# A change to a kernel

A Trainium2 kernel in Tile for eight cores. Each change is traced through the code before it is run; then its result is given, and at the end why.

## The inputs

From the reference program:

~~~python
D_MODEL = 1024
BATCH = 1
SEQ = 512
DEPTH = 1
D_RNN = 1344
LRU_BLOCKS = 4
LRU_BLOCK_W = D_RNN // LRU_BLOCKS
CONV_W = 4
LRU_C = 8.0
N_HEADS = 16
HEAD_DIM = 64
N_KV_GROUPS = 4
HEADS_PER_GROUP = N_HEADS // N_KV_GROUPS
CMP_BLOCK = 32
CMP_STRIDE = 16
SEL_BLOCK = 64
N_SELECT = 16
WINDOW = 512
PHI_HIDDEN = 256
Q_BLOCK = 32
SEL_FORCED = 1e4
NEG_INF = -1e30
REL_BUCKETS = 32
REL_MAX_DIST = 128
D_FF = 4 * D_MODEL
NORM_EPS = 1e-6
Q_W = N_HEADS * HEAD_DIM
KV_W = N_KV_GROUPS * HEAD_DIM
SPLIT_SIZES = (D_RNN, D_RNN, Q_W, KV_W, KV_W, KV_W, KV_W, KV_W, KV_W, 3 * N_HEADS, D_MODEL, D_MODEL)
D_IN = 2 * D_RNN + Q_W + 6 * KV_W + 3 * N_HEADS + 2 * D_MODEL
kernel_name = "hybrid_rglru_nsa_sqrelu"
~~~

The reference program's inputs, by name, type and shape, before any split over the cores:

~~~text
x: bfloat16 [1, 512, 1024]
norm_mix: bfloat16 [1, 1024]
w_in: bfloat16 [1, 1024, 7344]
conv_w: bfloat16 [1, 4, 1344]
conv_b: bfloat16 [1, 1344]
gate_a_w: bfloat16 [1, 4, 336, 336]
gate_a_b: bfloat16 [1, 4, 336]
gate_x_w: bfloat16 [1, 4, 336, 336]
gate_x_b: bfloat16 [1, 4, 336]
lru_lambda: bfloat16 [1, 1344]
phi_k_pe: bfloat16 [1, 32, 64]
phi_k_w1: bfloat16 [1, 2048, 256]
phi_k_w2: bfloat16 [1, 256, 64]
phi_v_pe: bfloat16 [1, 32, 64]
phi_v_w1: bfloat16 [1, 2048, 256]
phi_v_w2: bfloat16 [1, 256, 64]
q_norm: bfloat16 [1, 64]
kc_norm: bfloat16 [1, 64]
ks_norm: bfloat16 [1, 64]
kw_norm: bfloat16 [1, 64]
rel_bias: bfloat16 [32, 16]
proj_a: bfloat16 [1, 1344, 1024]
proj_b: bfloat16 [1, 1024, 1024]
w_out: bfloat16 [1, 1024, 1024]
norm_mlp: bfloat16 [1, 1024]
w_mlp_in: bfloat16 [1, 1024, 4096]
w_mlp_out: bfloat16 [1, 4096, 1024]
~~~

## The kernel

This version passes the check below.

~~~python
import math
import numpy as np
import ml_dtypes
from concourse import mybir, bass
ALL = [list(range(8))]
AF = mybir.ActivationFunctionType
OP = mybir.AluOpType
AX = mybir.AxisListType
BF = mybir.dt.bfloat16
F32 = mybir.dt.float32
M8 = ("core_a", "core_b", "hbm")
M4 = ("core_a", "core_b")
T = 512
D = 1024
NB = 32
EPS = 1e-6
NEG = -1e30
def input_shard_spec():
    return {
        "conv_w": (None, None, M4),
        "conv_b": (None, M4),
        "gate_a_w": (None, M4, None, "hbm"),
        "gate_a_b": (None, M4, "hbm"),
        "gate_x_w": (None, M4, None, "hbm"),
        "gate_x_b": (None, M4, "hbm"),
        "lru_lambda": (None, M8),
        "phi_k_pe": (None, "hbm", None),
        "phi_v_pe": (None, "hbm", None),
        "phi_k_w1": (None, "hbm", None),
        "phi_v_w1": (None, "hbm", None),
        "rel_bias": (None, M8),
        "proj_a": (None, None, M8),
        "proj_b": (None, None, M8),
        "w_out": (None, None, M8),
        "w_mlp_in": (None, None, M8),
        "w_mlp_out": (None, M8, None),
    }
def _bucket_onehot():
    dist = 511 - np.arange(1024)
    d = np.maximum(dist, 0)
    df = np.maximum(d.astype(np.float32), np.float32(1.0))
    large = 16 + (np.log(df / np.float32(16)) / np.float32(math.log(8.0)) * np.float32(16)).astype(np.int32)
    large = np.minimum(large, 31)
    b = np.where(d < 16, d, large)
    oh = np.zeros((33, 1024), np.float32)
    for i in range(1024):
        if dist[i] >= 0:
            oh[b[i], i] = 1.0
        else:
            oh[32, i] = 1.0
    return oh
def _consts():
    ident = np.eye(128, dtype=np.float32)
    anti = ident[::-1].copy()
    sel = np.zeros((128, 16), np.float32)
    for r in range(8):
        for a in range(16):
            sel[r * 16 + a, a] = 1.0
    c = np.concatenate([ident, anti, sel, np.ones((128, 16), np.float32)], axis=1)
    return c.astype(ml_dtypes.bfloat16)
def _selection():
    s = np.zeros((2, 336, 184), np.float32)
    for h in range(2):
        for c in range(168):
            s[h, h * 168 + c, 16 + c] = 1.0
    return s.astype(ml_dtypes.bfloat16)
def kernel(tc, ins, outs):
    nc = tc.nc
    from contextlib import ExitStack
    with ExitStack() as es:
        cp = es.enter_context(tc.sbuf_pool(name="cp", bufs=1))
        wk = es.enter_context(tc.sbuf_pool(name="wk", bufs=2))
        ps = es.enter_context(tc.psum_pool(name="ps", bufs=4))
        pt = es.enter_context(tc.psum_pool(name="pt", bufs=2))
        pss = es.enter_context(tc.psum_pool(name="pss", bufs=2))
        es.enter_context(nc.allow_low_precision("bf16 intermediates"))
        dr = es.enter_context(tc.tile_pool(name="dr", bufs=1, space=bass.MemoryType.DRAM))
        xT = cp.tile([128, 8, 8, 64], BF, name="xT")
        hg = cp.tile([128, 8, 128], F32, name="hg")
        yaA = cp.tile([128, 8, T], BF, name="yaA")
        yaB = cp.tile([40, 8, T], BF, name="yaB")
        ybg = [cp.tile([128, 8, 128], BF, name=f"ybg{i}") for i in range(4)]
        mgg = [cp.tile([128, 8, 128], BF, name=f"mgg{i}") for i in range(4)]
        hT = [cp.tile([128, 8, 128], BF, name=f"hT{i}") for i in range(4)]
        rcv = [cp.tile([128, D], BF, name=f"rcv{i}") for i in range(4)]
        res = [cp.tile([128, D], BF, name=f"res{i}") for i in range(4)]
        ex = dict(xT=xT, hg=hg, yaA=yaA, yaB=yaB, ybg=ybg, mgg=mgg, hT=hT, rcv=rcv, res=res)
        so = []
        for v in ex.values():
            so += [t[:] for t in (v if isinstance(v, list) else [v])]
        with tc.collective(replica_groups=ALL, shared_outs=so, sems=26) as col:
            _body(tc, nc, ins, outs, cp, wk, ps, pt, pss, dr, col, ex)
def _body(tc, nc, ins, outs, cp, wk, ps, pt, pss, dr, col, ex):
    ep = cp
    WHY = "core index is in range(8)"
    sems = iter(col.sems)
    def send(dst, src, how="R p f -> S p R f", **kw):
        s = next(sems)
        args = kw or dict(repeat=how)
        inc = col.remote_dma_broadcast_einops(dst, src, remote_sem=s, **args)
        col.wait_inc(s, inc, acquire=[dst])
    pid = nc.sync.partition_id()
    grp = nc.sync.snap(pid // 2, min_val=0, max_val=3)
    hf = nc.s_assert_within(nc.sync.snap(pid - grp * 2), 0, 1, skip_runtime_bounds_check_because=WHY)
    vpid = nc.vector.partition_id()
    vgrp = nc.vector.snap(vpid // 2, min_val=0, max_val=3)
    vhf = nc.s_assert_within(nc.vector.snap(vpid - vgrp * 2), 0, 1, skip_runtime_bounds_check_because=WHY)
    S = nc.sync.dma_start
    A = nc.scalar.dma_start
    K2 = ["xown", "junk", "xn", "oh", "tbl", "bp", "tr0", "tr1", "xo", "scb"]
    K1 = ["xc0", "xc1", "xc2", "ti0", "ti1", "th0", "th1", "v0", "v1", "hh0", "hh1", "xl"]
    W8 = ["wr", "pw1", "w1", "w2"]
    def tl(name, shape, dt=BF):
        for tag, names, n in (("k2", K2, 11), ("k1", K1, 16), ("w8", W8, 2)):
            if name in names:
                return wk.tile(shape, dt, name=name, tag=tag, bufs=n)
        return cp.tile(shape, dt, name=name)
    def mm(shape=(128, 512), dt=F32, name="mm"):
        return ps.tile(list(shape), dt, name=name, tag="mm")
    def flat(name):
        a = ins[name]
        return a[tuple(slice(None) for _ in a.shape)].flatten()
    wv = ins["w_in"].rearrange("l (k p) c -> p (l k) c", p=128)
    wkv = ins["w_in"][:, :, 3712:5248].rearrange("l (k p) (j g c) -> p (l k) j g c", p=128, j=6, g=4)
    cst = tl("cst", [128, 288])
    R1 = tl("R1", [8, 128])
    R1b = tl("R1b", [8, 128])
    R2 = tl("R2", [4, 128])
    R3 = tl("R3", [5, 336])
    R4 = tl("R4", [3, 184])
    pe = tl("pe", [16, 128])
    rb = tl("rb", [33, 2])
    oh = tl("oh", [33, 1024])
    nc.gpsimd.memset(R4[:, 0:16], 0.0)
    nc.gpsimd.memset(rb[32:33, :], NEG)
    A(out=cst[:], in_=nc.inline_tensor(_consts(), name="cst_tab")[:, :])
    A(out=R1[:], in_=flat("norm_mix").rearrange("(k p) -> k p", p=128))
    A(out=rb[0:32, :], in_=ins["rel_bias"][:, :])
    A(out=oh[:], in_=nc.inline_tensor(_bucket_onehot().astype(ml_dtypes.bfloat16), name="oh_tab")[:, :])
    G = nc.gpsimd.dma_start
    G(out=R3[0:4, :], in_=ins["conv_w"][0])
    G(out=R3[4:5, :], in_=ins["conv_b"][:, :])
    G(out=R4[0:1, 16:184], in_=ins["lru_lambda"][:, :])
    G(out=R4[1:2, 16:184], in_=ins["gate_a_b"][0])
    G(out=R4[2:3, 16:184], in_=ins["gate_x_b"][0])
    ident, anti, sel, ones = cst[:, 0:128], cst[:, 128:256], cst[:, 256:272], cst[:, 272:288]
    xown = tl("xown", [64, D])
    wr = tl("wr", [128, 8, 504])
    wt = tl("wt", [128, 8, 390])
    wc = tl("wc", [128, 8, 128])
    gw = tl("gw", [128, 3, 3, 184])
    pw1 = tl("pw1", [128, 16, 256])
    pw2 = tl("pw2", [128, 2, 2, 64])
    wg = tl("wg", [128, 8, 256])
    xo = tl("xo", [128, 4, 128])
    paA = tl("paA", [128, 8, 128])
    paB = tl("paB", [40, 8, 128])
    pbw = tl("pbw", [128, 8, 128])
    wo = tl("wo", [128, 8, 128])
    w1 = tl("w1", [128, 8, 512])
    w2 = tl("w2", [128, 4, 1024])
    nc.gpsimd.memset(gw[:, :, 0:2, 0:16], 0.0)
    with tc.manual_schedule(engines={mybir.EngineType.SP}):
        S(out=xown[:], in_=ins["x"][0, bass.ds(pid * 64, 64), :])
        for k in range(2):
            S(out=wr[:, k * 4:k * 4 + 4, 0:336], in_=wv[:, k * 4:k * 4 + 4, bass.ds(grp * 336, 336)])
        S(out=wr[:, :, 336:504], in_=wv[:, :, bass.ds(pid * 168 + 1344, 168)])
        S(out=R1b[:], in_=flat("norm_mlp").rearrange("(k p) -> k p", p=128))
        for j, nm in enumerate(["q_norm", "ks_norm", "kw_norm", "kc_norm"]):
            S(out=R2[j:j + 1, 0:64], in_=ins[nm][:, :])
        S(out=pe[:, 0:64], in_=ins["phi_k_pe"][0])
        S(out=pe[:, 64:128], in_=ins["phi_v_pe"][0])
    tbl = tl("tbl", [2, 1024])
    for c in range(2):
        p = mm()
        nc.tensor.matmul(p[0:2, :], lhsT=rb[:], rhs=oh[:, c * 512:(c + 1) * 512], start=True, stop=True)
        nc.vector.tensor_scalar(tbl[:, c * 512:(c + 1) * 512], p[0:2, :], -1.0, None, OP.mult)
    tbd = dr.tile([2, 1024], BF, name="tbd")
    nc.gpsimd.dma_start(out=tbd[:], in_=tbl[:])
    tbase = tbd[:]
    bp = tl("bp", [128, 2, 512])
    with nc.allow_non_contiguous_dma("toeplitz tables"):
        for h in range(2):
            nc.gpsimd.dma_start(out=bp[:, h, :], in_=bass.AP(tbase.tensor, tbase.offset + h * 1024, [[1, 128], [1, 512]]))
    epst = tl("epst", [128, 4], F32)
    nc.vector.memset(epst[:], -0.5)
    junk = tl("junk", [64, D])
    ss = tl("ss", [64, 1], F32)
    rs = tl("rs", [64, 1], F32)
    xn = tl("xn", [64, D])
    xl = tl("xl", [128, 8, 64])
    sv = tl("sv", [128, 64], F32)
    pv = pt.tile([128, 64], BF, name="pv", tag="tp")
    nc.tensor.transpose(pv[:, 0:8], R1[:], ident[0:8, 0:8])
    nc.vector.tensor_copy(sv[:, 0:8], pv[:, 0:8])
    gmf, gmlpf = sv[:, 0:8], sv[:, 8:16]
    nc.scalar.activation(junk[:], xown[:], AF.Square, accum_out=ss[:])
    nc.vector.tensor_scalar(ss[:], ss[:], 1.0 / D, EPS, OP.mult, OP.add)
    nc.gpsimd.tensor_tensor(rs[:], ss[:], epst[0:64, 0:1], OP.pow)
    nc.vector.tensor_scalar(xn[:], xown[:], rs[:], None, OP.mult)
    tpx = pt.tile([128, 8, 64], BF, name="tpx", tag="tp")
    for k in range(8):
        nc.tensor.transpose(tpx[:, k, :], xn[:, k * 128:(k + 1) * 128], ident[0:64, 0:64])
    lastx = None
    for q in range(2):
        ks_ = slice(q * 4, q * 4 + 4)
        lastx = nc.vector.tensor_tensor(xl[:, ks_, :], tpx[:, ks_, :], gmf[:, ks_].unsqueeze(2).to_broadcast([128, 4, 64]), OP.mult)
        send(xT[:, :, ks_, :] if False else ex["xT"][:, :, ks_, :], xl[:, ks_, :], "R p k t -> S p R k t")
    xT = ex["xT"]
    with tc.manual_schedule(engines={mybir.EngineType.SP}):
        d0 = S(out=wt[:, :, 0:128], in_=wv[:, :, bass.ds(pid * 128 + 2688, 128)])
        tc.add_manual_dep(d0.ins, lastx.ins.name, mybir.DependencyInfo(mybir.DependencyClass.Sync, mybir.DependencyReason.DATA), reason="x gather first")
        wtv = wt[:, :, 128:384].rearrange("p k (j b c) -> p k b j c", j=2, b=2)
        for b in range(2):
            for j in range(2):
                S(out=wtv[:, :, b, j, :], in_=wkv[:, :, 2 + 2 * b + j, bass.ds(grp, 1), :].rearrange("p k g c -> p k (g c)"))
        S(out=wt[:, :, 384:390], in_=wv[:, :, bass.ds(pid * 6 + 5248, 6)])
        for j, nm in enumerate(["gate_a_w", "gate_x_w"]):
            w = ins[nm][0, 0]
            S(out=gw[:, 0:2, j, 16:184], in_=w[0:256, :].rearrange("(k p) c -> p k c", p=128))
            S(out=gw[0:80, 2, j, 16:184], in_=w[256:336, :])
        stab = nc.inline_tensor(_selection().reshape(672, 184), name="sel_tab")
        S(out=gw[:, 0:2, 2, :], in_=stab[bass.ds(hf * 336, 256), :].rearrange("(k p) c -> p k c", p=128))
        S(out=gw[0:80, 2, 2, :], in_=stab[bass.ds(hf * 336 + 256, 80), :])
        for j in range(2):
            S(out=wc[:, :, j * 64:j * 64 + 64], in_=wkv[:, :, j, bass.ds(grp, 1), :].rearrange("p k g c -> p k (g c)"))
        S(out=pw1[0:64], in_=ins["phi_k_w1"][0].rearrange("(p d) j -> d p j", d=64))
        S(out=pw1[64:128], in_=ins["phi_v_w1"][0].rearrange("(p d) j -> d p j", d=64))
        S(out=pw2[:, 0], in_=ins["phi_k_w2"][0].rearrange("(k p) d -> p k d", p=128))
        S(out=pw2[:, 1], in_=ins["phi_v_w2"][0].rearrange("(k p) d -> p k d", p=128))
        S(out=wg[:, :, 0:128], in_=wv[:, :, bass.ds(pid * 128 + 5296, 128)])
        S(out=wg[:, :, 128:256], in_=wv[:, :, bass.ds(pid * 128 + 6320, 128)])
        S(out=xo[:], in_=ins["x"].rearrange("b (n p) d -> p (b n) d", p=128)[:, :, bass.ds(pid * 128, 128)])
        pav = ins["proj_a"][0].rearrange("(r c) d -> c r d", r=8)
        S(out=paA[:], in_=pav[40:168])
        S(out=paB[:], in_=pav[0:40])
        S(out=pbw[:], in_=ins["proj_b"][0].rearrange("(k p) d -> p k d", p=128))
        S(out=wo[:], in_=ins["w_out"][0].rearrange("(k p) d -> p k d", p=128))
        S(out=w1[:], in_=ins["w_mlp_in"][0].rearrange("(k p) d -> p k d", p=128))
        S(out=w2[:], in_=ins["w_mlp_out"][0].rearrange("(k p) d -> p k d", p=128))
    with tc.issue_after(lastx.ins):
        nc.vector.tensor_copy(R2[:, 64:128], R2[:, 0:64])
        pv2 = pt.tile([128, 64], BF, name="pv2", tag="tp")
        nc.tensor.transpose(pv2[:, 48:56], R1b[:], ident[0:8, 0:8])
        nc.tensor.transpose(pv2[:, 0:4], R2[:], ident[0:4, 0:4])
        for t in range(3):
            np_ = 128 if t < 2 else 80
            nc.tensor.transpose(pv2[0:np_, 8 + t * 8:8 + t * 8 + 5], R3[:, t * 128:t * 128 + np_], ident[0:5, 0:5])
        nc.tensor.transpose(pv2[:, 32:35], R4[:, 56:184], ident[0:3, 0:3])
        nc.tensor.transpose(pv2[0:56, 40:43], R4[:, 0:56], ident[0:3, 0:3])
        nc.vector.tensor_copy(sv[:, 8:16], pv2[:, 48:56])
        gnf = tl("gnf", [128, 4], F32)
        nc.vector.tensor_copy(gnf[:], pv2[:, 0:4])
        nc.vector.tensor_scalar(gnf[:, 0:1], gnf[:, 0:1], -0.125, None, OP.mult)
        cwf = tl("cwf", [128, 3, 8], F32)
        nc.vector.tensor_copy(cwf[:, 0:2, 0:5], pv2[:, 8:24].rearrange("p (a b) -> p a b", a=2)[:, :, 0:5])
        nc.vector.tensor_copy(cwf[0:80, 2, 0:5], pv2[0:80, 24:29])
        vf = tl("vf", [128, 2, 3], F32)
        nc.gpsimd.memset(vf[:, 1, :], 0.0)
        nc.vector.tensor_copy(vf[:, 0, :], pv2[:, 32:35])
        nc.vector.tensor_copy(vf[0:56, 1, :], pv2[0:56, 40:43])
        lam = vf[:, :, 0]
        hb = tl("hb", [128, 2, 2], F32)
        nc.vector.tensor_scalar(hb[:], vf[:, :, 1:3], 0.5, None, OP.mult)
        ab = tl("ab", [128, 2], F32)
        nc.scalar.activation(ab[:], lam, AF.Abs)
        nc.scalar.activation(ab[:], ab[:], AF.Exp, scale=-1.0)
        nc.scalar.activation(ab[:], ab[:], AF.Ln, bias=1.0)
        cc_ = tl("cc_", [128, 2], F32)
        nc.vector.tensor_scalar(cc_[:], lam, -1.0, 0.0, OP.mult, OP.max)
        nc.vector.tensor_tensor(cc_[:], cc_[:], ab[:], OP.add)
        nc.vector.tensor_scalar(cc_[:], cc_[:], -4.0, None, OP.mult)
    def p8(p):
        return p.rearrange("p (r t) -> p r t", r=8)
    us = []
    for j, (lo, hi) in enumerate([(0, 128), (128, 256), (256, 376), (376, 504)]):
        p = mm()
        for k in range(8):
            nc.tensor.matmul(p8(p[0:hi - lo, :]), lhsT=wr[:, k, lo:hi], rhs=xT[:, :, k, :], start=(k == 0), stop=(k == 7))
        if j < 3:
            np_ = 128 if j < 2 else 80
            u = tl(f"u{j}", [128, T + 4])
            nc.gpsimd.memset(u[:, 0:4], 0.0)
            nc.scalar.copy(u[0:np_, 4:], p[0:np_, :])
            t = wk.tile([128, T], F32, name="cvt", tag="k2", bufs=11)
            nc.scalar.activation(t[0:np_], p[0:np_, :], AF.Identity, bias=cwf[0:np_, j, 4:5], scale=cwf[0:np_, j, 3:4])
            xc = tl(f"xc{j}", [128, T])
            eng = nc.vector
            for tap in (2, 1, 0):
                dst = xc if tap == 0 else t
                eng.scalar_tensor_tensor(dst[0:np_], u[0:np_, 1 + tap:1 + tap + T], cwf[0:np_, j, tap:tap + 1], t[0:np_], OP.mult, OP.add)
            us.append((xc, np_))
            if j == 2:
                ugB = tl("ugB", [56, T])
                nc.scalar.activation(ugB[:], p[64:120, :], AF.Gelu_apprx_tanh)
        else:
            ugA = tl("ugA", [128, T])
            nc.scalar.activation(ugA[:], p[:], AF.Gelu_apprx_tanh)
    tiny = tl("tiny", [1, 2], F32)
    nc.scalar.activation(tiny[:], ugA[0:1, 0:2], AF.Exp)
    Bw = tl("Bw", [128, 2, 512])
    Bc = tl("Bc", [128, 2, 4, 31])
    nc.gpsimd.memset(Bc[:], -NEG)
    for h in range(2):
        p = mm()
        nc.tensor.matmul(p[:], lhsT=anti, rhs=bp[:, h, :], start=True, stop=True)
        nc.scalar.copy(Bw[:, h, :], p[:])
        for i in range(4):
            n = 7 + 8 * i
            o = 415 - 128 * i
            nc.gpsimd.tensor_copy(Bc[:, h, i, 0:n], Bw[:, h, o:o + 16 * (n - 1) + 1:16])
    qT = tl("qT", [128, T])
    kT = tl("kT", [128, 2, T])
    vv = tl("vv", [128, 4, 128])
    gt = tl("gt", [128, 4, 2, 3], F32)
    for n in range(4):
        p = mm()
        for k in range(8):
            for z in range(2):
                nc.tensor.matmul(p[64 * z:64 * z + 64, 0:390], lhsT=xT[:, 2 * n + z, k, :], rhs=wt[:, k, :], start=(k == 0), stop=(k == 7))
        sq = wk.tile([128, 4, 64], F32, name="sq")
        nc.scalar.activation(sq[:].rearrange("p a b -> p (a b)"), p[:, 0:256], AF.Square)
        s4 = wk.tile([128, 4], F32, name="s4")
        nc.vector.tensor_reduce(s4[:], sq[:], axis=AX.X, op=OP.add)
        nc.vector.tensor_scalar(s4[:], s4[:], 1.0 / 64, EPS, OP.mult, OP.add)
        r4 = wk.tile([128, 4], F32, name="r4")
        nc.gpsimd.tensor_tensor(r4[:], s4[:], epst[:], OP.pow)
        qn = wk.tile([128, 3, 128], BF, name="qn")
        nc.vector.tensor_tensor(qn[:, 0, :].rearrange("p (a b) -> p a b", a=2), p[:, 0:128].rearrange("p (a b) -> p a b", a=2),
                                r4[:, 0:2].unsqueeze(2).to_broadcast([128, 2, 64]), OP.mult)
        for d in range(2):
            nc.vector.tensor_tensor(qn[:, 1:3, d * 64:d * 64 + 64], p[:, 128:256].rearrange("p (a b) -> p a b", a=2),
                                    r4[:, 2:4].unsqueeze(2).to_broadcast([128, 2, 64]), OP.mult)
        nc.scalar.copy(vv[:, n, :], p[:, 256:384])
        nc.scalar.activation(gt[:, n].rearrange("p a b -> p (a b)"), p[:, 384:390], AF.Tanh, scale=0.5)
        tp = pt.tile([128, 3, 128], BF, name="tpq", tag="tp")
        for j in range(3):
            nc.tensor.transpose(tp[:, j, :], qn[:, j, :], ident)
        cs = slice(n * 128, (n + 1) * 128)
        nc.scalar.mul(qT[:, cs], tp[:, 0, :], gnf[:, 0:1])
        nc.vector.tensor_scalar(kT[:, 0, cs], tp[:, 1, :], gnf[:, 1:2], None, OP.mult)
        nc.vector.tensor_scalar(kT[:, 1, cs], tp[:, 2, :], gnf[:, 2:3], None, OP.mult)
    nc.vector.tensor_scalar(gt[:], gt[:], 0.5, 0.5, OP.mult, OP.add)
    p = mm()
    for k in range(8):
        nc.tensor.matmul(p8(p[:]), lhsT=wc[:, k, :], rhs=xT[:, :, k, :], start=(k == 0), stop=(k == 7))
    kcx = tl("kcx", [128, 16, 32])
    nc.vector.tensor_copy(kcx[:, :, 0:31], p[:, bass.ds(vhf * 16, 496)].rearrange("p (n b) -> p b n", b=16))
    pp = pt.tile([128, 16], BF, name="pp", tag="tp")
    nc.tensor.transpose(pp[:, 0:16], pe[:], ident[0:16, 0:16])
    nc.scalar.copy(kcx[:, :, 31:32].rearrange("p b n -> p (b n)"), pp[:, 0:16])
    hp = tl("hp", [128, 2, 2, 32], F32)
    pk = [mm(name=f"phk{i}") for i in range(2)]
    for m in range(2):
        for b in range(16):
            for s in range(2):
                lw = pw1[64 * s:64 * s + 64, b, m * 128:(m + 1) * 128]
                nc.tensor.matmul(pk[s][:, m * 32:m * 32 + 32], lhsT=lw, rhs=kcx[64 * s:64 * s + 64, b, :], start=(b == 0), stop=(b == 15))
    for s in range(2):
        nc.scalar.copy(hp[:, :, s, :], pk[s][:, 0:64].rearrange("p (m n) -> p m n", m=2))
    hg = ex["hg"]
    send(hg[:], hp[:].rearrange("p a b c -> p (a b c)"))
    def gates(p, typs, lo, hi):
        for k in range(3):
            xc, kp = us[k]
            for typ, base in typs:
                nc.tensor.matmul(p[base:base + hi - lo, :], lhsT=gw[0:kp, k, typ, lo:hi], rhs=xc[0:kp, :], start=(k == 0), stop=(k == 2))
    st = []
    for j, (np_, lo, hi) in enumerate([(128, 56, 184), (56, 0, 56)]):
        c1 = cc_[0:np_, j:j + 1]
        pr = mm()
        if j == 0:
            gates(pr, [(0, 0)], lo, hi)
            pi = mm()
            gates(pi, [(1, 0)], lo, hi)
            pi_ = pi[:]
        else:
            gates(pr, [(0, 0), (1, 64)], lo, hi)
            pi_ = pr[64:120, :]
        tr = tl(f"tr{j}", [128, T], F32)
        nc.scalar.activation(tr[0:np_], pr[0:np_], AF.Tanh, bias=hb[0:np_, j, 0:1], scale=0.5)
        ti = tl(f"ti{j}", [128, T])
        nc.scalar.activation(ti[0:np_], pi_, AF.Tanh, bias=hb[0:np_, j, 1:2], scale=0.5)
        th = tl(f"th{j}", [128, T])
        nc.scalar.activation(th[0:np_], tr[0:np_], AF.Tanh, bias=c1, scale=c1)
        px = mm()
        gates(px, [(2, 0)], lo, hi)
        v = tl(f"v{j}", [128, T])
        nc.vector.scalar_tensor_tensor(v[0:np_], ti[0:np_], 1.0, px[0:np_], OP.add, OP.mult)
        st.append((tr, v, th, c1))
    m2 = wk.tile([128, 2, T], BF, name="m2", tag="k2", bufs=11)
    nc.gpsimd.memset(m2[:, 1, :], 0.0)
    aa = []
    def rnn1():
        for j, np_ in enumerate([128, 56]):
            tr, v, th, c1 = st[j]
            a = tl(f"a{j}", [128, T], F32)
            nc.scalar.activation(a[0:np_], tr[0:np_], AF.Exp, bias=c1, scale=c1)
            m = m2[0:np_, j, :]
            nc.vector.tensor_tensor(m, a[0:np_], a[0:np_], OP.mult)
            nc.vector.scalar_tensor_tensor(m, m, 1.0, th[0:np_], OP.add, OP.mult)
            aa.append(a)
        nc.scalar.activation(m2[:], m2[:], AF.Sqrt, scale=-0.25)
        nc.vector.memset(m2[:, :, 0:1], 0.5)
    def rnn2():
        yab = []
        for j, np_ in enumerate([128, 56]):
            tr, v, th, c1 = st[j]
            a = aa[j]
            eng = nc.vector if j == 0 else nc.gpsimd
            eng.tensor_tensor(v[0:np_], v[0:np_], m2[0:np_, j, :], OP.mult)
            hh = tl(f"hh{j}", [128, T])
            nc.vector.tensor_tensor_scan(hh[0:np_], a[0:np_], v[0:np_], 0.0, OP.mult, OP.add)
            y = tl(f"ya{j}", [128, T])
            lasty = eng.tensor_tensor(y[0:np_], hh[0:np_], (ugA if j == 0 else ugB)[0:np_], OP.mult)
            if j == 0:
                with tc.issue_after(lasty.ins):
                    for k in range(8):
                        nc.vector.tensor_scalar(w1[:, k, :], w1[:, k, :], gmlpf[:, k:k + 1], None, OP.mult)
            yab.append(y)
        send(ex["yaA"][:], yab[0][:])
        send(ex["yaB"][:], yab[1][16:56, :])
    yb = [tl(f"yb{i}", [128, 128]) for i in range(4)]
    Pst = {}
    def sm(i):
        w = (i + 1) * 128
        lt = wk.tile([128, 2, 2], F32, name="lt", bufs=4)
        for b in range(2):
            for h in range(2):
                sp = pss.tile([128, 512], F32, name="sp", tag="s")
                nc.tensor.matmul(sp[:, 0:w], lhsT=qT[64 * h:64 * h + 64, i * 128:(i + 1) * 128], rhs=kT[64 * h:64 * h + 64, b, 0:w], start=True, stop=True)
                sb = wk.tile([128, 512], F32, name="sb", tag="k2", bufs=11)
                mx = wk.tile([128, 1], F32, name="mx", bufs=4)
                nc.vector.tensor_tensor_reduce(sb[:, 0:w], sp[:, 0:w], Bw[:, h, 512 - w:512], 1.0, 3e38, OP.add, OP.min, mx[:])
                P = wk.tile([128, 512], BF, name="P", tag="k1", bufs=16)
                nc.scalar.activation(P[:, 0:w], sb[:, 0:w], AF.Exp, bias=mx[:], scale=-1.0, accum_out=lt[:, h, b:b + 1])
                Pst[i, h, b] = P
        nc.vector.reciprocal(lt[:], lt[:])
        nc.vector.tensor_tensor(lt[:], lt[:], gt[:, i, :, 1:3], OP.mult)
        for h in range(2):
            for b in range(2):
                P = Pst[i, h, b]
                nc.vector.tensor_scalar(P[:, 0:w], P[:, 0:w], lt[:, h, b:b + 1], None, OP.mult)
    def pv(i):
        w = (i + 1) * 128
        op = mm(name="op")
        for h in range(2):
            tpp = pt.tile([128, 2, 512], BF, name="tpp", tag="tp")
            for b in range(2):
                for j in range(i + 1):
                    nc.tensor.transpose(tpp[:, b, j * 128:(j + 1) * 128], Pst[i, h, b][:, j * 128:(j + 1) * 128], ident)
            PT = wk.tile([128, 2, 512], BF, name="PT", tag="k2", bufs=11)
            if h == 0:
                nc.vector.tensor_copy(PT[:, :, 0:w], tpp[:, :, 0:w])
            else:
                nc.scalar.copy(PT[:, :, 0:w], tpp[:, :, 0:w])
            po = op[64 * h:64 * h + 64, 0:128]
            nc.tensor.matmul(po, lhsT=vc[:], rhs=pcT[:, h * 4 + i, :], start=True, stop=False)
            for b in range(2):
                for j in range(i + 1):
                    nc.tensor.matmul(po, lhsT=vv[:, j, b * 64:(b + 1) * 64], rhs=PT[:, b, j * 128:(j + 1) * 128], start=False, stop=(b == 1 and j == i))
        nc.vector.tensor_copy(yb[i][:], op[:, 0:128])
    def s_yb(i):
        send(ex["ybg"][i][:], yb[i][:])
    ma = tl("ma", [128, T], F32)
    yaA, yaB = ex["yaA"], ex["yaB"]
    def proj_a():
        pa = mm(name="pa")
        for r in range(8):
            nc.tensor.matmul(pa[:], lhsT=paA[:, r, :], rhs=yaA[:, r, :], start=(r == 0), stop=False)
        for r in range(8):
            nc.tensor.matmul(pa[:], lhsT=paB[:, r, :], rhs=yaB[:, r, :], start=False, stop=(r == 7))
        nc.vector.scalar_tensor_tensor(ma[:], sg[:, 0, :], 1.0, pa[:], OP.add, OP.mult)
    def s_mg(i):
        cs = slice(i * 128, (i + 1) * 128)
        pb = mm(name="pb")
        for k in range(8):
            nc.tensor.matmul(pb[:, 0:128], lhsT=pbw[:, k, :], rhs=ex["ybg"][i][:, k, :], start=(k == 0), stop=(k == 7))
        mb = wk.tile([128, 128], F32, name="mb")
        nc.vector.scalar_tensor_tensor(mb[:], sg[:, 1, cs], 1.0, pb[:, 0:128], OP.add, OP.mult)
        mg = wk.tile([128, 128], BF, name="mg", bufs=4)
        nc.vector.tensor_tensor(mg[:], ma[:, cs], mb[:], OP.add)
        send(ex["mgg"][i][:], mg[:])
    def s_h(i):
        cs = slice(i * 128, (i + 1) * 128)
        ph = mm(name="ph")
        for k in range(8):
            nc.tensor.matmul(ph[:, 0:128], lhsT=wo[:, k, :], rhs=ex["mgg"][i][:, k, :], start=(k == 0), stop=(k == 7))
        ho = wk.tile([128, 128], BF, name="ho", bufs=4)
        nc.vector.scalar_tensor_tensor(ho[:], ph[:, 0:128], 0.5, xoT[:, cs], OP.mult, OP.add)
        send(ex["hT"][i][:], ho[:])
    def s_a(i):
        h = ex["hT"][i]
        p = mm()
        for m in range(4):
            for k in range(8):
                nc.tensor.matmul(p[:, m * 128:(m + 1) * 128], lhsT=w1[:, k, m * 128:(m + 1) * 128], rhs=h[:, k, :], start=(k == 0), stop=(k == 7))
        hq = wk.tile([128, 8, 128], BF, name="hq", tag="k2", bufs=11)
        nc.vector.tensor_tensor(hq[:], h[:], h[:], OP.mult)
        rl = wk.tile([128, 512], BF, name="rl", tag="k1", bufs=16)
        nc.scalar.activation(rl[:], p[:], AF.Relu)
        z2 = wk.tile([128, 4, 128], BF, name="z2", tag="k1", bufs=16)
        nc.vector.tensor_tensor(z2[:].rearrange("p a b -> p (a b)"), rl[:], rl[:], OP.mult)
        pn = pss.tile([128, 1], F32, name="pn", tag="s")
        for k in range(8):
            nc.tensor.matmul(pn[:], lhsT=hq[:, k, :], rhs=ones[:, 0:1], start=(k == 0), stop=(k == 7))
        r2 = wk.tile([128, 1], F32, name="r2")
        nc.vector.tensor_scalar(r2[:], pn[:], 1.0 / D, EPS, OP.mult, OP.add)
        nc.vector.reciprocal(r2[:], r2[:])
        part = wk.tile([128, D], BF, name="part", bufs=3)
        for q in range(2):
            p = mm()
            for k in range(4):
                nc.tensor.matmul(p[:], lhsT=z2[:, k, :], rhs=w2[:, k, q * 512:(q + 1) * 512], start=(k == 0), stop=(k == 3))
            if q == 0:
                nc.vector.tensor_scalar(part[:, 0:512], p[:], r2[:], None, OP.mult)
            else:
                nc.scalar.mul(part[:, 512:1024], p[:], r2[:])
        send(ex["rcv"][i][:], part[:], rearrange="R (S a) f -> S (R a) f", sizes={"a": 16})
    def s_f(i):
        r = ex["rcv"][i]
        pf = mm(name="pf")
        for k in range(8):
            nc.tensor.matmul(pf[:, k * 16:(k + 1) * 16], lhsT=r[:, k * 128:(k + 1) * 128], rhs=sel, start=True, stop=True)
        ft = wk.tile([128, 8, 16], BF, name="ft")
        nc.vector.tensor_tensor(ft[:], pf[:, 0:128].rearrange("p (k a) -> p k a", k=8), ex["hT"][i][:, :, bass.ds(vpid * 16, 16)], OP.add)
        tf = pt.tile([128, 128], BF, name="tf", tag="tp")
        nc.tensor.transpose(tf[:], ft[:].rearrange("p k a -> p (k a)"), ident)
        fin = wk.tile([128, 128], BF, name="fin", bufs=4)
        nc.vector.tensor_copy(fin[:], tf[:])
        send(ex["res"][i][:], fin[:], repeat="R (k t) d -> S (R t) (k d)", sizes={"k": 8})
        nc.sync.dma_start(out=outs[0][0, i * 128:(i + 1) * 128, :], in_=ex["res"][i][:])
    rnn1()
    sm(0)
    sg = tl("sg", [128, 2, T])
    for j in range(2):
        p = mm()
        for k in range(8):
            nc.tensor.matmul(p8(p[:]), lhsT=wg[:, k, j * 128:(j + 1) * 128], rhs=xT[:, :, k, :], start=(k == 0), stop=(k == 7))
        nc.scalar.activation(sg[:, j, :], p[:], AF.Tanh, scale=0.5)
    xoT = tl("xoT", [128, T])
    tpx2 = pt.tile([128, T], BF, name="tpx2", tag="tp")
    for n in range(4):
        nc.tensor.transpose(tpx2[:, n * 128:(n + 1) * 128], xo[:, n, :], ident)
    nc.scalar.copy(xoT[:], tpx2[:])
    rnn2()
    sm(1)
    hs = tl("hs", [128, 2, 2, 32], F32)
    hsf = hs[:].rearrange("p a b c -> p (a b c)")
    nc.vector.tensor_copy(hsf, hg[:, bass.ds(vgrp * 2, 1), :].rearrange("p a f -> p (a f)"))
    nc.vector.tensor_tensor(hsf, hsf, hg[:, bass.ds(vgrp * 2 + 1, 1), :].rearrange("p a f -> p (a f)"), OP.add)
    hx = tl("hx", [128, 2, 2, 31], F32)
    nc.vector.tensor_tensor(hx[:].rearrange("p a b c -> p (a b) c"), hs[:, :, :, 0:31].rearrange("p a b c -> p (a b) c"),
                            hs[:, :, :, 31:32].rearrange("p a b c -> p (a b) c").to_broadcast([128, 4, 31]), OP.add)
    g1 = tl("g1", [128, 2, 2, 31], F32)
    nc.vector.tensor_tensor(g1[:], hx[:], hx[:], OP.mult)
    nc.vector.tensor_scalar(g1[:], g1[:], 0.044715, 1.0, OP.mult, OP.add)
    nc.vector.tensor_tensor(g1[:], g1[:], hx[:], OP.mult)
    nc.vector.tensor_scalar(g1[:], g1[:], -40.0, None, OP.max)
    nc.scalar.activation(g1[:], g1[:], AF.Exp, scale=-2.0 * math.sqrt(2.0 / math.pi))
    nc.vector.tensor_scalar(g1[:], g1[:], 1.0, None, OP.add)
    nc.vector.reciprocal(g1[:], g1[:])
    hgl = tl("hgl", [128, 2, 2, 31])
    nc.vector.tensor_tensor(hgl[:], g1[:], hx[:], OP.mult)
    pc = mm()
    for s in range(2):
        for m in range(2):
            nc.tensor.matmul(pc[0:31, s * 64:(s + 1) * 64], lhsT=hgl[:, m, s, :], rhs=pw2[:, s, m, :], start=(m == 0), stop=(m == 1))
    vc = tl("vc", [31, 64])
    nc.scalar.copy(vc[:], pc[0:31, 64:128])
    kcn = tl("kcn", [31, 2, 64])
    kj = tl("kj", [31, 64], F32)
    kss = tl("kss", [31, 1], F32)
    nc.scalar.activation(kj[:], pc[0:31, 0:64], AF.Square, accum_out=kss[:])
    nc.vector.tensor_scalar(kss[:], kss[:], 1.0 / 64, EPS, OP.mult, OP.add)
    krs = tl("krs", [31, 1], F32)
    nc.gpsimd.tensor_tensor(krs[:], kss[:], epst[0:31, 0:1], OP.pow)
    for j in range(2):
        nc.vector.tensor_scalar(kcn[:, j, :], pc[0:31, 0:64], krs[:], None, OP.mult)
    tpk = pt.tile([128, 32], BF, name="tpk", tag="tp")
    nc.tensor.transpose(tpk[:, 0:31], kcn[:].rearrange("p a b -> p (a b)"), ident[0:31, 0:31])
    kcT = tl("kcT", [128, 31])
    nc.vector.tensor_scalar(kcT[:], tpk[:, 0:31], gnf[:, 3:4], None, OP.mult)
    scp = [mm(name="sc") for _ in range(2)]
    for h in range(2):
        for i in range(4):
            o = i * 31
            nc.tensor.matmul(scp[h][:, o:o + 31], lhsT=qT[64 * h:64 * h + 64, i * 128:(i + 1) * 128], rhs=kcT[64 * h:64 * h + 64, :], start=True, stop=True)
    scb = tl("scb", [128, 8, 31], F32)
    for h in range(2):
        nc.vector.tensor_tensor(scb[:, h * 4:h * 4 + 4, :], scp[h][:, 0:124].rearrange("p (a b) -> p a b", a=4), Bc[:, h], OP.add)
    cm = tl("cm", [128, 8], F32)
    nc.vector.tensor_reduce(cm[:], scb[:], axis=AX.X, op=OP.min)
    nc.vector.tensor_scalar(cm[:], cm[:], 1e29, None, OP.min)
    nc.vector.tensor_tensor(scb[:], scb[:], cm[:].unsqueeze(2).to_broadcast([128, 8, 31]), OP.subtract)
    nc.scalar.activation(scb[:], scb[:], AF.Exp, scale=-1.0)
    cl = tl("cl", [128, 8], F32)
    nc.vector.tensor_reduce(cl[:], scb[:], axis=AX.X, op=OP.add)
    nc.vector.tensor_scalar(cl[:], cl[:], 1e-30, None, OP.max)
    nc.vector.reciprocal(cl[:], cl[:])
    for h in range(2):
        nc.vector.tensor_tensor(cl[:, h * 4:h * 4 + 4], cl[:, h * 4:h * 4 + 4], gt[:, :, h, 0], OP.mult)
    pcb = tl("pcb", [128, 8, 31])
    nc.vector.tensor_tensor(pcb[:], scb[:], cl[:].unsqueeze(2).to_broadcast([128, 8, 31]), OP.mult)
    pcT = tl("pcT", [31, 8, 128])
    tpc = pt.tile([31, 8, 128], BF, name="tpc", tag="tp")
    for j in range(8):
        nc.tensor.transpose(tpc[:, j, :], pcb[:, j, :], ident)
    nc.scalar.copy(pcT[:], tpc[:])
    pv(0); s_yb(0); pv(1); s_yb(1); sm(2)
    proj_a(); s_mg(0); pv(2); s_yb(2); sm(3); s_h(0); s_mg(1); pv(3); s_yb(3)
    s_a(0); s_h(1); s_mg(2); s_f(0); s_a(1); s_h(2); s_mg(3); s_f(1)
    s_a(2); s_h(3); s_f(2); s_a(3); s_f(3)
~~~

## The check

Each version is built for the chip and then run in the instruction-level simulator with its race detector on. The run must end, and the outputs must be finite and agree with the reference within bounds. A version can fail by a data race, a semaphore race, a deadlock, NaN or inf, wrong values, a read of memory that it has not written, or a refusal by the build. The simulator fills memory that was never written with NaN and refuses most reads of bytes that still belong to an earlier tile. Tile gives a tile its slot at its first write; tiles of one tag take their slots in the order in which the code first writes them, while other ready work may be reordered; a deadlock over slots is found when the kernel is built.

## Change 1, to the kernel above

~~~diff
--- before.py
+++ after.py
@@ -182,8 +182,6 @@
     with nc.allow_non_contiguous_dma("toeplitz tables"):
         for h in range(2):
             nc.gpsimd.dma_start(out=bp[:, h, :], in_=bass.AP(tbase.tensor, tbase.offset + h * 1024, [[1, 128], [1, 512]]))
-    epst = tl("epst", [128, 4], F32)
-    nc.vector.memset(epst[:], -0.5)
     junk = tl("junk", [64, D])
     ss = tl("ss", [64, 1], F32)
     rs = tl("rs", [64, 1], F32)
@@ -195,9 +193,8 @@
     nc.vector.tensor_copy(sv[:, 0:8], pv[:, 0:8])
     gmf, gmlpf = sv[:, 0:8], sv[:, 8:16]
     nc.scalar.activation(junk[:], xown[:], AF.Square, accum_out=ss[:])
-    nc.vector.tensor_scalar(ss[:], ss[:], 1.0 / D, EPS, OP.mult, OP.add)
-    nc.gpsimd.tensor_tensor(rs[:], ss[:], epst[0:64, 0:1], OP.pow)
-    nc.vector.tensor_scalar(xn[:], xown[:], rs[:], None, OP.mult)
+    nc.gpsimd.tensor_scalar(rs[:], ss[:], D * EPS, -0.5, OP.add, OP.pow)
+    nc.vector.tensor_scalar(xn[:], xown[:], rs[:], math.sqrt(D), OP.mult, OP.mult)
     tpx = pt.tile([128, 8, 64], BF, name="tpx", tag="tp")
     for k in range(8):
         nc.tensor.transpose(tpx[:, k, :], xn[:, k * 128:(k + 1) * 128], ident[0:64, 0:64])
@@ -251,7 +248,8 @@
         nc.vector.tensor_copy(sv[:, 8:16], pv2[:, 48:56])
         gnf = tl("gnf", [128, 4], F32)
         nc.vector.tensor_copy(gnf[:], pv2[:, 0:4])
-        nc.vector.tensor_scalar(gnf[:, 0:1], gnf[:, 0:1], -0.125, None, OP.mult)
+        nc.vector.tensor_scalar(gnf[:, 0:1], gnf[:, 0:1], -1.0, None, OP.mult)
+        nc.vector.tensor_scalar(gnf[:, 1:4], gnf[:, 1:4], 8.0, None, OP.mult)
         cwf = tl("cwf", [128, 3, 8], F32)
         nc.vector.tensor_copy(cwf[:, 0:2, 0:5], pv2[:, 8:24].rearrange("p (a b) -> p a b", a=2)[:, :, 0:5])
         nc.vector.tensor_copy(cwf[0:80, 2, 0:5], pv2[0:80, 24:29])
@@ -314,17 +312,16 @@
     vv = tl("vv", [128, 4, 128])
     gt = tl("gt", [128, 4, 2, 3], F32)
     for n in range(4):
-        p = mm()
+        p = pss.tile([128, 512], F32, name="pq", tag="s")
         for k in range(8):
             for z in range(2):
                 nc.tensor.matmul(p[64 * z:64 * z + 64, 0:390], lhsT=xT[:, 2 * n + z, k, :], rhs=wt[:, k, :], start=(k == 0), stop=(k == 7))
-        sq = wk.tile([128, 4, 64], F32, name="sq")
+        sq = wk.tile([128, 4, 64], F32, name="sq", bufs=4)
         nc.scalar.activation(sq[:].rearrange("p a b -> p (a b)"), p[:, 0:256], AF.Square)
-        s4 = wk.tile([128, 4], F32, name="s4")
+        s4 = wk.tile([128, 4], F32, name="s4", bufs=4)
         nc.vector.tensor_reduce(s4[:], sq[:], axis=AX.X, op=OP.add)
-        nc.vector.tensor_scalar(s4[:], s4[:], 1.0 / 64, EPS, OP.mult, OP.add)
-        r4 = wk.tile([128, 4], F32, name="r4")
-        nc.gpsimd.tensor_tensor(r4[:], s4[:], epst[:], OP.pow)
+        r4 = wk.tile([128, 4], F32, name="r4", bufs=4)
+        nc.gpsimd.tensor_scalar(r4[:], s4[:], 64 * EPS, -0.5, OP.add, OP.pow)
         qn = wk.tile([128, 3, 128], BF, name="qn")
         nc.vector.tensor_tensor(qn[:, 0, :].rearrange("p (a b) -> p a b", a=2), p[:, 0:128].rearrange("p (a b) -> p a b", a=2),
                                 r4[:, 0:2].unsqueeze(2).to_broadcast([128, 2, 64]), OP.mult)
@@ -360,6 +357,41 @@
         nc.scalar.copy(hp[:, :, s, :], pk[s][:, 0:64].rearrange("p (m n) -> p m n", m=2))
     hg = ex["hg"]
     send(hg[:], hp[:].rearrange("p a b c -> p (a b c)"))
+    hs = tl("hs", [128, 2, 2, 32], F32)
+    hsf = hs[:].rearrange("p a b c -> p (a b c)")
+    nc.vector.tensor_copy(hsf, hg[:, bass.ds(vgrp * 2, 1), :].rearrange("p a f -> p (a f)"))
+    nc.vector.tensor_tensor(hsf, hsf, hg[:, bass.ds(vgrp * 2 + 1, 1), :].rearrange("p a f -> p (a f)"), OP.add)
+    hx = tl("hx", [128, 2, 2, 31], F32)
+    nc.vector.tensor_tensor(hx[:].rearrange("p a b c -> p (a b) c"), hs[:, :, :, 0:31].rearrange("p a b c -> p (a b) c"),
+                            hs[:, :, :, 31:32].rearrange("p a b c -> p (a b) c").to_broadcast([128, 4, 31]), OP.add)
+    g1 = tl("g1", [128, 2, 2, 31], F32)
+    nc.vector.tensor_tensor(g1[:], hx[:], hx[:], OP.mult)
+    nc.vector.tensor_scalar(g1[:], g1[:], 0.044715, 1.0, OP.mult, OP.add)
+    nc.vector.tensor_tensor(g1[:], g1[:], hx[:], OP.mult)
+    nc.vector.tensor_scalar(g1[:], g1[:], -40.0, None, OP.max)
+    nc.scalar.activation(g1[:], g1[:], AF.Exp, scale=-2.0 * math.sqrt(2.0 / math.pi))
+    nc.vector.tensor_scalar(g1[:], g1[:], 1.0, None, OP.add)
+    nc.vector.reciprocal(g1[:], g1[:])
+    hgl = tl("hgl", [128, 2, 2, 31])
+    nc.vector.tensor_tensor(hgl[:], g1[:], hx[:], OP.mult)
+    pc = mm()
+    for s in range(2):
+        for m in range(2):
+            nc.tensor.matmul(pc[0:31, s * 64:(s + 1) * 64], lhsT=hgl[:, m, s, :], rhs=pw2[:, s, m, :], start=(m == 0), stop=(m == 1))
+    vc = tl("vc", [31, 64])
+    nc.scalar.copy(vc[:], pc[0:31, 64:128])
+    kcn = tl("kcn", [31, 2, 64])
+    kj = tl("kj", [31, 64], F32)
+    kss = tl("kss", [31, 1], F32)
+    nc.scalar.activation(kj[:], pc[0:31, 0:64], AF.Square, accum_out=kss[:])
+    krs = tl("krs", [31, 1], F32)
+    nc.gpsimd.tensor_scalar(krs[:], kss[:], 64 * EPS, -0.5, OP.add, OP.pow)
+    for j in range(2):
+        nc.vector.tensor_scalar(kcn[:, j, :], pc[0:31, 0:64], krs[:], None, OP.mult)
+    tpk = pt.tile([128, 32], BF, name="tpk", tag="tp")
+    nc.tensor.transpose(tpk[:, 0:31], kcn[:].rearrange("p a b -> p (a b)"), ident[0:31, 0:31])
+    kcT = tl("kcT", [128, 31])
+    nc.vector.tensor_scalar(kcT[:], tpk[:, 0:31], gnf[:, 3:4], None, OP.mult)
     def gates(p, typs, lo, hi):
         for k in range(3):
             xc, kp = us[k]
@@ -545,42 +577,6 @@
     nc.scalar.copy(xoT[:], tpx2[:])
     rnn2()
     sm(1)
-    hs = tl("hs", [128, 2, 2, 32], F32)
-    hsf = hs[:].rearrange("p a b c -> p (a b c)")
-    nc.vector.tensor_copy(hsf, hg[:, bass.ds(vgrp * 2, 1), :].rearrange("p a f -> p (a f)"))
-    nc.vector.tensor_tensor(hsf, hsf, hg[:, bass.ds(vgrp * 2 + 1, 1), :].rearrange("p a f -> p (a f)"), OP.add)
-    hx = tl("hx", [128, 2, 2, 31], F32)
-    nc.vector.tensor_tensor(hx[:].rearrange("p a b c -> p (a b) c"), hs[:, :, :, 0:31].rearrange("p a b c -> p (a b) c"),
-                            hs[:, :, :, 31:32].rearrange("p a b c -> p (a b) c").to_broadcast([128, 4, 31]), OP.add)
-    g1 = tl("g1", [128, 2, 2, 31], F32)
-    nc.vector.tensor_tensor(g1[:], hx[:], hx[:], OP.mult)
-    nc.vector.tensor_scalar(g1[:], g1[:], 0.044715, 1.0, OP.mult, OP.add)
-    nc.vector.tensor_tensor(g1[:], g1[:], hx[:], OP.mult)
-    nc.vector.tensor_scalar(g1[:], g1[:], -40.0, None, OP.max)
-    nc.scalar.activation(g1[:], g1[:], AF.Exp, scale=-2.0 * math.sqrt(2.0 / math.pi))
-    nc.vector.tensor_scalar(g1[:], g1[:], 1.0, None, OP.add)
-    nc.vector.reciprocal(g1[:], g1[:])
-    hgl = tl("hgl", [128, 2, 2, 31])
-    nc.vector.tensor_tensor(hgl[:], g1[:], hx[:], OP.mult)
-    pc = mm()
-    for s in range(2):
-        for m in range(2):
-            nc.tensor.matmul(pc[0:31, s * 64:(s + 1) * 64], lhsT=hgl[:, m, s, :], rhs=pw2[:, s, m, :], start=(m == 0), stop=(m == 1))
-    vc = tl("vc", [31, 64])
-    nc.scalar.copy(vc[:], pc[0:31, 64:128])
-    kcn = tl("kcn", [31, 2, 64])
-    kj = tl("kj", [31, 64], F32)
-    kss = tl("kss", [31, 1], F32)
-    nc.scalar.activation(kj[:], pc[0:31, 0:64], AF.Square, accum_out=kss[:])
-    nc.vector.tensor_scalar(kss[:], kss[:], 1.0 / 64, EPS, OP.mult, OP.add)
-    krs = tl("krs", [31, 1], F32)
-    nc.gpsimd.tensor_tensor(krs[:], kss[:], epst[0:31, 0:1], OP.pow)
-    for j in range(2):
-        nc.vector.tensor_scalar(kcn[:, j, :], pc[0:31, 0:64], krs[:], None, OP.mult)
-    tpk = pt.tile([128, 32], BF, name="tpk", tag="tp")
-    nc.tensor.transpose(tpk[:, 0:31], kcn[:].rearrange("p a b -> p (a b)"), ident[0:31, 0:31])
-    kcT = tl("kcT", [128, 31])
-    nc.vector.tensor_scalar(kcT[:], tpk[:, 0:31], gnf[:, 3:4], None, OP.mult)
     scp = [mm(name="sc") for _ in range(2)]
     for h in range(2):
         for i in range(4):
~~~

### Trace

**Step 1, hunks in order.**
- H1: drops `epst` (128x4 F32, pool `cp`) and its memset.
- H2: `rs` becomes one Pool `tensor_scalar` (add, pow); `xn` gains a second factor `math.sqrt(D)`.
- H3: `gnf` column 0 is scaled by -1.0 instead of -0.125, and columns 1 to 3 by 8.0.
- H4: the q/k loop takes its PSUM tile from `pss`, tag "s", instead of "mm"; `sq`, `s4`, `r4` get bufs=4; `r4` is one Pool `tensor_scalar`.
- H5 and H6: the block from `hs` to `kcT` moves from after `sm(1)` to just after the `hg` send; `krs` is rewritten. It touches `hg`, one "mm" tile (`pc`), one "tp" tile (`tpk`) and `cp` tiles.

**Step 2, H1: does any reader of `epst` survive?** The old readers were the three `OP.pow` lines for `rs`, `r4` and `krs`. All three are replaced by immediates. No other printed line names `epst`, so no undefined name remains. The memset fed only those readers, so no other wait goes with it.

**Step 3, H2 values.** The old rs was (S/1024 + 1e-6)^-0.5. The new rs is (S + 1024e-6)^-0.5. Since S + 1024e-6 = 1024(S/1024 + 1e-6), the new rs is the old one divided by 32, and `math.sqrt(D)` is 32. So `xn` is the same up to rounding. S is written by `accum_out=ss[:]` on ACT before the Pool read. The removed line updated `ss` in place, and nothing later reads `ss`.

Operands: Pool reads and writes `ss` and `rs`, both SBUF, F32, [64,1]. No PSUM is involved, which is what the Trainium skill's GPSIMD page forbids for that engine. The two scalars are immediates, which are fp32. For `xn`, VectorE takes a [P,1] pointer scalar with an immediate; the Vector page's same-dtype rule concerns two pointers, so it is not broken. Whether Pool's `tensor_scalar` takes pow as its second op is not stated by the Trainium skill. Pow already runs on Pool in `tensor_tensor` form, which is suggestive but does not settle it; this stays a small residual risk.

**Step 4, H3 against H4: do the factors of 8 cancel everywhere?** The new r4 is (S + 64e-6)^-0.5, the old one divided by 8, for all four columns: two q heads, ks, kw.
- q: `nc.scalar.mul(qT[:, cs], tp[:, 0, :], gnf[:, 0:1])`. Old product: r·(-0.125g). New: (r/8)·(-g). Equal.
- ks and kw use `gnf[:, 1:2]` and `gnf[:, 2:3]`. New: (r/8)·(8g). Equal.
- kc: krs is divided by 8 and `gnf[:, 3:4]` carries 8. Equal.

The R2 row order is q, ks, kw, kc, so columns 1:4 are exactly the three k norms. Each `gnf` column has only these readers. `qn` and `kcn` in bf16 shrink by a power of two, which costs no precision. The two in-place `gnf` writes cover disjoint columns after the copy, on VectorE, and Tile tracks the dependencies. Both factors are exact in fp32.

**Step 5, H4: PSUM slots.** `pq` is 512 x 4 = 2048 bytes, one bank. Banks total ps 4 + pt 2 + pss 2 = 8. Tag "s" is first written in the order pq0, pq1, pq2, pq3, then `sp` of sm(0) and so on, and `pn` much later.
- n=0 and n=1 take the two free banks.
- n=2 waits for pq0's readers: Square, the three `qn` products, the `vv` copy, the Tanh. Those need `r4` from Pool and nothing later than n=0.
- n=3 waits for pq1 likewise.
- sm(0)'s first `sp` waits for pq2. Its own `qT` and `kT` inputs are columns 0:128, which need only n=0; pq2 too is earlier in program order.

Could `qn` (2 bufs) or "tp" (2 bufs) close a circle? qn2 waits for the transposes of qn0, which wait only for a "tp" bank freed by earlier evacuations. Every wait points backwards in program order, so none closes.

Accumulation: z=0 writes partitions 0-63 and z=1 writes 64-127. These are different quadrants, so the interleaved `start` flags do not clear one another, by the zero-region rule of the skill's PSUM page. Each half is a single group over 390 columns.

**Step 6, H4: space.** The increase is 2 x 1024 bytes for `sq` plus tens of bytes. A rough sum: shared tiles 69632, other `cp` about 58260, k2 22528, k1 16384, w8 16384, other `wk` about 16500; roughly 199700 of about 212800. The margin exceeds 5 KiB.

**Step 7, H5: who writes what the moved block reads?**
- `hg`: the send just above it, with `col.wait_inc(s, inc, acquire=[dst])`, precedes the first read. `send` calls keep their order, so the semaphore indices do not shift; the count is 2+1+2+20 = 25 of 26.
- `vgrp` is set at the top on the Vector engine, which does the reads: indices 0..7 step 2, plus 1, within 8.
- `pw2` is loaded on SP right after `pw1`. Nothing in front of it needs a slot that this block frees: `wr` and `pw1` take the two w8 slots, and `xo` comes after `pw2`. `w1` and `w2`, which do wait for slots, also follow.
- `gnf` and `ident` are written earlier.
- `vc` and `kcT` are used later, by `pv(i)` and `scp`. Names `p`, `pc`, `pp` clash with nothing live: `p` is rebound before its next use, and `pc` is not read after kcn.

Partial writes: `hs` is fully written (128 of 128 columns), and `hx` reads 0:31 and 31:32. `pc` columns 0:128 on partitions 0:31 are all written before reading. `tpk[:, 0:31]` is written on all 128 partitions, since kcn flattens to 128 columns.

**Step 8, H5: deadlock across cores or slots?** "mm" order is now: projections, Bw, wc, pk0, pk1, pc, pr, pi, px, and so on. `pc` waits for the gather from all eight cores. Each core's send needs only `hp`, hence pk and earlier work, and each core reaches it without waiting on `hg`. So every core sends before any must receive.

The gates' `pr` may now be held behind `pc` in tag order. `pc` needs VectorE, ACT (`Exp`), Pool (`krs`) and `pw2`, none of which needs `pr`. If the send is issued on SP behind `w2`, `w2` waits for `pw1`'s readers, the phi matmuls, which precede `hp`; still no circle.

"tp" order: tpq x4, pp, tpk, tpx2. `tpk` waits for a tpq bank or pp, both drained by earlier lines, and is freed by the `kcT` write. Tags k1 and k2 get no new or moved tile, so their order is unchanged.

**Step 9, H5: races and bank sharing.** `pc` is read by ACT (`vc`, `kj`) and VectorE (`kcn`) in one bank; a simultaneous read would collide by the PSUM page, but the same-bank accesses of two engines within a tile are serialised by Tile's bank tracking. `kss` passes from ACT to Pool, `krs` from Pool to VectorE, with tracked dependencies. In `pc`, group s=0 ends before s=1 starts, so the second clear of the bits harms nothing. `hg` is not written again, so the earlier read frees nothing prematurely.

**Step 10, weighing.** The scalings cancel, the slot orders of "s", "mm" and "tp" have only backward waits, and the moved block has its writers ahead of it. The riskiest new access is the early read of `hg`, closed by `col.wait_inc(s, inc, acquire=[dst])` in the send above it. The remaining doubt is a builder objection to Pool's add/pow `tensor_scalar`. The forecast is a pass.

Verdict before the run: it passes the check (chance of passing: 85 in 100).

### Result

The version was refused by the build.

~~~text
AssertionError: tensor_scalar on nc.gpsimd: op0=add and op1=pow must each be one of bypass, add, subtract, mult, max, min, is_equal, is_gt, is_ge, is_le, is_lt, the Pool engine's TENSOR_SCALAR op set (neuron-cc: NCC_IXCG966 "Instruction engine check failed (Pool)"; a bit-vector op pair is a Vector-engine-only form there, NCC_IBIR766). not_equal and the bit-vector ops run on nc.vector.tensor_scalar; divide, pow, mod and abs_max on neither engine's tensor_scalar
~~~

## Trying a fix

The message names `op0=add` and `op1=pow` on `nc.gpsimd`. Add is in its list for Pool's `tensor_scalar`; pow is not, and the message says that neither engine's `tensor_scalar` takes it. Steps 3 and 10 left exactly this open as a doubt. Change 1 wrote the form at three places: `rs`, `r4` and `krs`. Each replaced a VectorE `tensor_scalar` and a Pool `tensor_tensor` with pow against `epst`, which built before; the change also removed `epst`. A repair can supply the sum S + n·EPS through permitted ops and raise it to -0.5 by `tensor_tensor`, at all three places. Doing the add on Pool keeps the VectorE hop removed and leaves the constants `D * EPS` and `64 * EPS` with their cancelling factors 32 and 8. For the `tensor_tensor` form the exponent tile `epst` has to return.

~~~diff
--- before.py
+++ after.py
@@ -183,4 +183,6 @@
         for h in range(2):
             nc.gpsimd.dma_start(out=bp[:, h, :], in_=bass.AP(tbase.tensor, tbase.offset + h * 1024, [[1, 128], [1, 512]]))
+    epst = tl("epst", [128, 4], F32)
+    nc.vector.memset(epst[:], -0.5)
     junk = tl("junk", [64, D])
     ss = tl("ss", [64, 1], F32)
@@ -194,5 +196,6 @@
     gmf, gmlpf = sv[:, 0:8], sv[:, 8:16]
     nc.scalar.activation(junk[:], xown[:], AF.Square, accum_out=ss[:])
-    nc.gpsimd.tensor_scalar(rs[:], ss[:], D * EPS, -0.5, OP.add, OP.pow)
+    nc.gpsimd.tensor_scalar(rs[:], ss[:], D * EPS, None, OP.add)
+    nc.gpsimd.tensor_tensor(rs[:], rs[:], epst[0:64, 0:1], OP.pow)
     nc.vector.tensor_scalar(xn[:], xown[:], rs[:], math.sqrt(D), OP.mult, OP.mult)
     tpx = pt.tile([128, 8, 64], BF, name="tpx", tag="tp")
@@ -322,5 +325,6 @@
         nc.vector.tensor_reduce(s4[:], sq[:], axis=AX.X, op=OP.add)
         r4 = wk.tile([128, 4], F32, name="r4", bufs=4)
-        nc.gpsimd.tensor_scalar(r4[:], s4[:], 64 * EPS, -0.5, OP.add, OP.pow)
+        nc.gpsimd.tensor_scalar(r4[:], s4[:], 64 * EPS, None, OP.add)
+        nc.gpsimd.tensor_tensor(r4[:], r4[:], epst[:], OP.pow)
         qn = wk.tile([128, 3, 128], BF, name="qn")
         nc.vector.tensor_tensor(qn[:, 0, :].rearrange("p (a b) -> p a b", a=2), p[:, 0:128].rearrange("p (a b) -> p a b", a=2),
@@ -386,5 +390,6 @@
     nc.scalar.activation(kj[:], pc[0:31, 0:64], AF.Square, accum_out=kss[:])
     krs = tl("krs", [31, 1], F32)
-    nc.gpsimd.tensor_scalar(krs[:], kss[:], 64 * EPS, -0.5, OP.add, OP.pow)
+    nc.gpsimd.tensor_scalar(krs[:], kss[:], 64 * EPS, None, OP.add)
+    nc.gpsimd.tensor_tensor(krs[:], krs[:], epst[0:31, 0:1], OP.pow)
     for j in range(2):
         nc.vector.tensor_scalar(kcn[:, j, :], pc[0:31, 0:64], krs[:], None, OP.mult)
~~~

Pool's `tensor_scalar` now holds only add, which the message allows, and pow returns to the `tensor_tensor` form that the passing kernel used. The in-place second operation reads and writes the same partitions, so each Q7 core meets only its own data, and Tile tracks the dependence. `epst` costs 16 bytes per partition before padding. The factors still cancel. The refusal came before scheduling could be judged, so a slot deadlock around the moved `pc` block remains the chief risk. Chance of passing: 85 in 100.

The patched version passed the check.

The run confirms that the three `tensor_scalar` lines were the fault and that nothing they hid fails the check, the moved block and `pq` tiles included; the patched version was not run on a chip. The patch cures the fault and adds no needless order. It gives up the removal of `epst` and the single Pool instruction at `rs`, `r4` and `krs`; no run tested a hunk alone. No other printed line has the pair.

## Why change 1 failed

The deciding rule comes from the build's message: each op of a Pool `tensor_scalar` must be in that instruction's own op set, whatever other Pool instructions accept. Before the change the lines were protected by their form: the power was a `tensor_tensor` with -0.5 read from `epst`, and the scale and add stood in `nc.vector.tensor_scalar`.

On a chip. The build refuses this version, so no program exists and nothing reaches a chip.

The trace in hindsight. Step 3 went wrong. It asked the deciding question, wrote that pow on Pool in `tensor_tensor` form "is suggestive but does not settle it", and then left it as "a small residual risk". An op allowed in one instruction form was taken as likely to be allowed in another.

The printed code gave a warning before the run: every pow in the passing kernel uses `tensor_tensor`, with a whole tile `epst` kept only to hold -0.5, while its `tensor_scalar` lines use only mult, add, max and min. A constant tile that an immediate could replace is a hint that the immediate form is closed, though not a proof.

Steps 4 and 6 to 9 hold, and the patched version, which keeps the rescaling, the `pq` tiles and the moved block, passed. Step 10 named the `hg` read as the riskiest access, but the doubt that it listed second was the one that decided.

To carry over. When a change moves an op into another instruction form, as here from a Pool `tensor_tensor` to a Pool `tensor_scalar` with immediates, check each op against the op set of the new instruction on its engine. The message here allows pow on neither engine's `tensor_scalar`.
